# A change to a kernel

A Trainium2 kernel in Tile. Each change is traced through the code before it is run; then its result is given, and at the end why.

## The inputs

From the reference program:

~~~python
D_MODEL = 1024
BATCH = 1
SEQ = 128
DEPTH = 2
DEC_BATCH = 1
DEC_SEQ = 256
PAST_LEN = 128
GRID_W = 64
HEAD_DIM = 64
N_HEADS_A = 8
N_HEADS_B = 8
D_A = N_HEADS_A * HEAD_DIM
D_B = N_HEADS_B * HEAD_DIM
WIN_R = 8
WIN_C = 16
Q_BLK_C = 16
K_BAND_C = 32
N_HEADS_C = 8
DK_C = D_MODEL // N_HEADS_C
DV_C = D_MODEL // N_HEADS_C
D_C = N_HEADS_C * DK_C
D_IN_EVEN = 3 * D_A + 4 * D_B
D_IN_ODD = 5 * D_C
D_FF = ((8 * D_MODEL // 3 + 255) // 256) * 256
RET_CHUNK = 64
HGRN_CHUNK = 32
ROPE_BASE = 10000.0
EPS = 1e-6
MASK_NEG = -1e30
F_MIN = 1e-30
N_EVEN = (DEPTH + 1) // 2
N_ODD = DEPTH // 2
kernel_name = "hybrid_na_retention_hgrn2_diffusion_step"
F32 = jnp.float32
_drawn_inputs = setup_inputs
def setup_inputs(seed: int = 0) -> dict:
    key = jax.random.key(seed)
    ks = jax.random.split(key, 20)
    def nrm(k, shape, s):
        return jax.random.normal(k, shape, F32) * s
    ret_base = jnp.log(-jnp.log(1.0 - jnp.power(2.0, -5.0 - jnp.arange(N_HEADS_B, dtype=F32))))
    return {
        "x_prompt": nrm(ks[0], (BATCH, SEQ, D_MODEL), 1.0),
        "x_sample": nrm(ks[1], (DEC_BATCH, DEC_SEQ, D_MODEL), 1.0),
        "cache_kv": nrm(ks[2], (DEC_BATCH, N_EVEN, 2, N_HEADS_A, PAST_LEN, HEAD_DIM), 1.0),
        "state_ret": nrm(ks[3], (DEC_BATCH, N_EVEN, 2, N_HEADS_B, HEAD_DIM, HEAD_DIM), 0.5),
        "state_hgrn": nrm(ks[4], (DEC_BATCH, N_ODD, 2, N_HEADS_C, DK_C, DV_C), 0.5),
        "c": nrm(ks[5], (DEC_BATCH, D_MODEL), 1.0),
        "c_ctx": nrm(ks[6], (D_MODEL,), 1.0),
        "w_mod": nrm(ks[7], (DEPTH, D_MODEL, 6 * D_MODEL), 0.5 * D_MODEL ** -0.5),
        "b_mod": nrm(ks[8], (DEPTH, 6 * D_MODEL), 0.02),
        "norm_g": 1.0 + nrm(ks[9], (DEPTH, 4, D_MODEL), 0.02),
        "w_in_even": nrm(ks[10], (N_EVEN, D_MODEL, D_IN_EVEN), D_MODEL ** -0.5),
        "w_out_even": nrm(ks[11], (N_EVEN, D_A + D_B, D_MODEL), (D_A + D_B) ** -0.5),
        "rpb": nrm(ks[12], (N_EVEN, N_HEADS_A, 2 * WIN_R - 1, 2 * WIN_C - 1), 0.1),
        "ret_decay": ret_base + nrm(ks[13], (N_EVEN, 2, N_HEADS_B), 0.1),
        "w_in_odd": nrm(ks[14], (N_ODD, D_MODEL, D_IN_ODD), D_MODEL ** -0.5),
        "w_out_odd": nrm(ks[15], (N_ODD, D_C, D_MODEL), D_C ** -0.5),
        "hgrn_lb": nrm(ks[16], (N_ODD, 2, D_C), 1.0),
        "hgrn_gnorm": 1.0 + nrm(ks[17], (N_ODD, DV_C), 0.02),
        "w_ffn_in": nrm(ks[18], (DEPTH, D_MODEL, 2 * D_FF), D_MODEL ** -0.5),
        "w_ffn_out": nrm(ks[19], (DEPTH, D_FF, D_MODEL), D_FF ** -0.5),
    }
def setup_inputs(seed=0):
    import zlib
    import numpy as np
    out = dict(_drawn_inputs(seed))
    spreads = {}
    factors = {'state_hgrn': 37.3, 'rpb': 8.0, 'hgrn_gnorm': 64.0}
    for name, (base, spread) in spreads.items():
        noise = np.random.default_rng([zlib.crc32(name.encode()), seed]).standard_normal(out[name].shape)
        drawn = base * np.exp(spread * noise) if base else spread * noise
        out[name] = __import__('jax').numpy.asarray(drawn.astype(out[name].dtype))
    for name, factor in factors.items():
        out[name] = (out[name] * factor).astype(out[name].dtype)
    return out
~~~

## The kernel

This version passes the check below. Parts that the changes do not touch are left out, as marked.

~~~python
from collections import deque
from contextlib import ExitStack
import numpy as np
import concourse.bacc as bacc
import concourse.bass as bass
import concourse.tile as tile
from concourse import mybir
from concourse.bass_utils import run_bass_kernel_spmd
F32 = mybir.dt.float32
F32R = mybir.dt.float32r
U8 = mybir.dt.uint8
AF = mybir.ActivationFunctionType
ALU = mybir.AluOpType
AX = mybir.AxisListType
P = 128
D = 1024
KT = 8
NS = 256
NP = 128
NT = NS + NP
# ... lines 21 to 25 left out
WIN_R, WIN_C = 8, 16
# ... lines 27 to 36 left out
    return t.name, p0, p0 + dims[0][1], lo, hi + 1
class Op:
    __slots__ = ("eng", "call", "outs", "ins", "cost", "table")
    def __init__(self, eng, call, outs, ins, cost, table=None):
# ... lines 41 to 54 stand in the diff
    def spawn(self, gen, prio, late=0.0, margin=0.0):
        self.streams.append(Stream(gen, prio, late, margin))
    def deps(self, op):
        t = 0.0
# ... lines 59 to 62 left out
        for name, a, b, lo, hi in op.outs:
            for r in self.mem.get(name, ()):
                if r[0] < b and a < r[1] and r[2] < hi and lo < r[3]:
                    if r[4] > t and op.eng != "PE":
# ... lines 67 to 73 stand in the diff
        if op.eng == "SP":
            c["SP"] = t + 0.07
            end = c["DMA"] = max(t + 1.5, c["DMA"]) + op.cost
        else:
            cost = op.cost
# ... lines 79 to 86 stand in the diff
                if r[0] == a and r[1] == b and r[2] == lo and r[3] == hi:
                    r[5] = max(r[5], end)
                    break
            else:
                rs.append([a, b, lo, hi, 0.0, end])
        for name, a, b, lo, hi in op.outs:
            rs = self.mem.setdefault(name, [])
            rs[:] = [r for r in rs if not (a <= r[0] and r[1] <= b and lo <= r[2] and r[3] <= hi)]
            rs.append([a, b, lo, hi, end, 0.0])
        op.call()
    def advance(self, s):
        s.wait = None
        while True:
# ... lines 100 to 107 left out
            else:
                s.head = item if isinstance(item, tuple) else (item,)
                return True
    def run(self, until):
        while not until():
            moved = True
            while moved:
                moved = False
                for s in list(self.streams):
                    if s.head is None and (s.wait is None or s.wait()):
                        moved = True
                        if self.advance(s) is None:
                            self.streams.remove(s)
            best = key = None
            for s in self.streams:
                if s.head is None:
                    continue
                op = s.head[0]
                t = max(self.clock[op.eng], self.deps(op) + (s.margin if op.eng == "PE" else 0.0))
                late = s.late() if callable(s.late) else s.late
                prio = s.prio() if callable(s.prio) else s.prio
                k = (int((t + late) * 20), prio, t)
                if key is None or k < key:
                    best, key = s, k
            if best is None:
                if until():
                    return
                raise RuntimeError("no stream can go on")
            ops, best.head = best.head, None
            for op in ops:
                self.emit(op)
# ... lines 139 to 143 left out
class Build:
    def __init__(self, nc):
        self.nc = nc
    def mm(self, out, lhsT, rhs, start=True, stop=True):
        n = width(rhs)
        cost = n * (1 if rhs.dtype == F32R and n >= 256 else 4) / 2400
        cost *= {32: 0.3, 64: 0.56}.get(out.shape[0], 1.0)
        return Op("PE", lambda: self.nc.tensor.matmul(out, lhsT=lhsT, rhs=rhs, start=start, stop=stop),
                  [out], [lhsT, rhs], cost + 0.004)
    def transpose(self, out, in_, ident):
        return Op("PE", lambda: self.nc.tensor.transpose(out, in_, ident), [out], [in_], 0.11)
    def act(self, out, in_, func=AF.Copy, bias=None, scale=1.0, accum=None):
        kw = {"scale": scale}
        ins, outs = [in_], [out]
        if bias is not None:
            kw["bias"] = bias
            ins.append(bias)
        if not isinstance(scale, float):
            ins.append(scale)
        if accum is not None:
            kw["accum_out"] = accum
            outs.append(accum)
        table = None if func in (AF.Copy, AF.Identity, AF.Square) else func
        return Op("ACT", lambda: self.nc.scalar.activation(out, in_, func, **kw), outs, ins,
                  0.1 + width(in_) / 1200, table)
    def tt(self, out, a, b, op, pool=False):
        n = width(out)
        if pool:
            return Op("POOL", lambda: self.nc.gpsimd.tensor_tensor(out=out, in0=a, in1=b, op=op), [out], [a, b],
                      0.12 + n * 0.0021)
        return Op("DVE", lambda: self.nc.vector.tensor_tensor(out=out, in0=a, in1=b, op=op), [out], [a, b],
                  0.06 + n / 960)
    def ts(self, out, a, s1, op0, s2=None, op1=None):
        ins = [a] + [s for s in (s1, s2) if s is not None and not isinstance(s, float)]
        kw = {} if op1 is None else {"op1": op1}
        return Op("DVE", lambda: self.nc.vector.tensor_scalar(out=out, in0=a, scalar1=s1, scalar2=s2, op0=op0, **kw),
                  [out], ins, 0.19 + width(out) / 1920)
    def stt(self, out, a, s, b, op0, op1, accum=None):
        ins = [a, b] + ([] if isinstance(s, float) else [s])
        outs = [out] + ([] if accum is None else [accum])
        kw = {} if accum is None else {"accum_out": accum}
        return Op("DVE", lambda: self.nc.vector.scalar_tensor_tensor(out=out, in0=a, scalar=s, in1=b, op0=op0, op1=op1, **kw),
                  outs, ins, 0.1 + width(out) / 960)
    def copy(self, out, a):
        return Op("DVE", lambda: self.nc.vector.tensor_copy(out, a), [out], [a], 0.06 + width(out) / 960)
    def pcopy(self, out, a):
        return Op("POOL", lambda: self.nc.gpsimd.tensor_copy(out, a), [out], [a], 0.1 + width(out) * 0.0017)
    def recip(self, out, a):
        return Op("DVE", lambda: self.nc.vector.reciprocal(out, a), [out], [a], 0.1 + width(out) * 0.0065)
    def reduce_max(self, out, a):
        return Op("DVE", lambda: self.nc.vector.tensor_reduce(out=out, in_=a, axis=AX.X, op=ALU.max), [out], [a],
                  0.06 + width(a) / 960)
    def select(self, out, mask, data):
        return Op("DVE", lambda: self.nc.vector.copy_predicated(out, mask, data), [out], [mask, data, out],
                  0.06 + width(out) / 960)
    def zero(self, out):
        return Op("POOL", lambda: self.nc.gpsimd.memset(out, 0.0), [out], [], 0.1 + width(out) * 0.001)
    def dma(self, out, in_):
# ... lines 202 to 208 stand in the diff
def plan_kinner(ms, nk):
    flat = [(k, m) for m in ms for k in range(nk)]
    return [flat[i:i + 8] for i in range(0, len(flat), 8)]
PLAN_E1 = plan_kouter([4, 5, 6, 7, 0, 1], KT, 6)
# ... lines 213 to 228 left out
def pack(w, plans):
    K, M = w.shape
    t = w.reshape(K // P, P, M // P, P).transpose(0, 2, 1, 3)
    order = [km for plan in plans for chunk in plan for km in chunk]
    ks = np.array([k for k, _ in order])
    ms = np.array([m for _, m in order])
    t = t[ks, ms].reshape(-1, 8, P, P).transpose(0, 2, 1, 3)
    return np.ascontiguousarray(t).reshape(-1, P, 8 * P)
MOD_CHUNKS = ([(j, 8 + j) for j in range(8)]
# ... lines 238 to 248 stand in the diff
        t = w[l].reshape(D, 48, P)[:, list(MOD_CHUNKS[c])]
        if kind == "pe":
            out.append(t.reshape(KT, P, 256).transpose(1, 0, 2).reshape(P, 2048))
        else:
            out.append(t.transpose(2, 1, 0).reshape(P, 2048))
# ... lines 254 to 299 left out
    s, tt = i[:, None] % 64, i[None, :64]
# ... lines 301 to 306 left out
def bias_table(rpb):
# ... lines 308 to 310 left out
    ro = r[None, :] - r[:, None] + (WIN_R - 1)
# ... lines 312 to 318 left out
class Free:
    def __init__(self, items):
        self.q = deque(items)
    def take(self, n=1, keep=0):
        yield lambda: len(self.q) >= n + keep
        return [self.q.popleft() for _ in range(n)]
    def give(self, *items):
        self.q.extend(items)
class Bag:
    pass
# ... lines 329 to 333 left out
def emit_all(nc, tc, ctx, io, outs):
    cp = ctx.enter_context(tc.tile_pool(name="cp", bufs=1))
    pp = ctx.enter_context(tc.tile_pool(name="pp", bufs=1, space=bass.MemoryType.PSUM))
    M, I = Machine(), Build(nc)
    MUL, ADD, SUB = ALU.mult, ALU.add, ALU.subtract
    def sb(pool, name, shape, dtype=F32):
        return pool.tile([P] + list(shape), dtype, tag=name, name=name)
    banks = Free([sb(pp, f"bank{i}", [512]) for i in range(8)])
# ... lines 342 to 353 left out
    mod = [sb(cp, f"mod{l}", [48, 2]) for l in range(2)]
    eps, wz = sb(cp, "eps", [1]), sb(cp, "wz", [1])
    acc, rB = sb(cp, "acc", [NT]), sb(cp, "rB", [NT])
    rs = [sb(cp, f"rs{i}", [96]) for i in range(2)]
    scr = Free([sb(cp, f"scr{i}", [NT]) for i in range(6)])
    wb = Free([sb(cp, f"wb{i}", [2]) for i in range(8)])
    mraw = Free([sb(cp, f"mraw{i}", [2048]) for i in range(2)])
    mev = Free([sb(cp, "mev", [512])])
    W = Bag()
    W.raw = [sb(cp, f"wr{i}", [8, P]) for i in range(3)]
    W.hi = [sb(cp, f"wh{i}", [8, P], F32R) for i in range(3)]
    W.lo = [sb(cp, f"wl{i}", [8, P], F32R) for i in range(3)]
    W.order = [w[i] for w in (io["w_in_even"], io["w_out_even"], io["w_ffn_in"][0], io["w_ffn_out"][0],
                              io["w_in_odd"], io["w_out_odd"], io["w_ffn_in"][1], io["w_ffn_out"][1])
               for i in range(w.shape[0])]
    W.loaded = W.split = W.used = W.next = 0
    W.hungry = W.few = False
    W.norm = None
    def load_weights():
        for i, w in enumerate(W.order):
            yield lambda: W.split > i - 3
            yield lambda: start.loads >= (1, 2, 3, 5, 6, 7, 8)[min(i, 6)]
            yield I.dma(W.raw[i % 3], w.rearrange("p (t c) -> p t c", t=8))
            W.loaded = i + 1
    def split_weights():
        for i in range(len(W.order)):
            yield lambda: W.loaded > i and W.used > i - 3
            r, a, b = W.raw[i % 3], W.hi[i % 3], W.lo[i % 3]
            yield I.act(a, r)
            yield I.tt(b, r, a, SUB, pool=W.norm is not None and len(W.norm.hs) < KT)
            W.split = i + 1
# ... lines 385 to 391 stand in the diff
    start.loads = 0
    def load_mods():
        for i, (kind, l, ci) in enumerate(MOD_ORDER):
            r, = yield from mraw.take()
            yield I.dma(r, io["w_mod"][i])
            (mods.pe if kind == "pe" else mods.dve).append((l, ci, r))
            if i < KT:
                yield I.dma(x[:, i], io["xT"][:, i])
                start.loads = i + 1
    def mod_finish(l, ci, n, src):
        f0, f1 = MOD_CHUNKS[ci]
        if f1 - f0 == KT:
            base, j = f0 - f0 % KT, f0 % KT
            m = mod[l][:, base:base + 2 * KT].rearrange("p (f c) w -> p f c w", f=2)[:, :, j:j + n]
# ... lines 406 to 408 left out
            yield I.stt(mod[l][:, f1:f1 + n], mod[l][:, f1:f1 + n], 1.0, g, ADD, MUL)
        else:
            m, flat = mod[l][:, f0:f0 + 2 * n], src.rearrange("p c f w -> p (c f) w")
# ... lines 412 to 414 left out
        mods.done.update((l, c) for c in range(ci, ci + n))
    def mod_pe():
        for l, *chunks in MOD_PE:
            yield lambda: mods.n < mods.allow and (not W.few or mods.flying == 0 and W.norm.r1 is None)
            yield lambda: mods.pe and not W.hungry
            mods.flying += 1
            b, = yield from banks.take(1, 0 if mods.n < 8 or W.few else 2)
            for i in range(len(chunks)):
                yield lambda: len(mods.pe) > 0
                r = mods.pe.popleft()[2]
                rk = r.rearrange("p (k c) -> p k c", k=KT)
                for k0 in (0, 4):
# ... lines 427 to 433 stand in the diff
        e, = yield from mev.take()
        yield I.act(e[:, :256 * n], b[:, :256 * n])
        yield tuple(I.mm(b[:, 2 * i:2 * i + 2], e[:, P * i:P * i + P], sel) for i in range(2 * n))
        mev.give(e)
        yield from mod_finish(l, chunks[0], n, b[:, :4 * n].rearrange("p (c f w) -> p c f w", c=n, f=2))
        banks.give(b)
        mods.flying -= 1
# ... lines 441 to 464 stand in the diff
        if cols == NX:
            yield lambda: W.norm.began if eager else ready(0)
            W.hungry = not eager
            W.few = eager
# ... lines 469 to 471 left out
            W.hungry = False
        for chunk in plan:
            i = W.next
            W.next += 1
            yield lambda: W.split > i
            hi, lo = W.hi[i % 3], W.lo[i % 3]
            for t, (k, m) in enumerate(chunk):
# ... lines 479 to 484 left out
                yield (I.mm(o, hi[:, t], xh[:, k, :cols], first, False),
                       I.mm(o, hi[:, t], xl[:, k, :cols], False, False),
                       I.mm(o, lo[:, t], xh[:, k, :cols], False, last))
# ... lines 488 to 494 left out
        W.few = False
# ... lines 496 to 520 left out
    def apart(out, r):
        return I.tt(out, r.unsqueeze(1).to_broadcast([P, 4, 96]), mask, MUL)
    class Post:
# ... lines 524 to 527 left out
        def __call__(self, m, b):
# ... lines 529 to 540 left out
            for who, a, e in HALVES:
                yield I.ts(self.y(m)[:, a:e], ps[:, a:e], mod[self.l][:, f, who:who + 1], MUL)
            banks.give(b)
            if 0 < n < KT - 1:
                yield lambda: self.added >= 0
                yield I.tt(acc, acc, sq, ADD)
                scr.give(sq)
                self.added += 1
            self.stored.add(m)
    class Norm:
        def __init__(self, l, which, post, early):
            self.l, self.which, self.post = l, which, post
            self.x = self.e = self.used = 0
            self.el = self.h = 0
            self.hs = set()
            self.r2 = self.r1 = None
            self.began = False
            if post is None:
                M.spawn(self.loads(), 0)
            else:
                if early:
                    W.norm = self
# ... lines 563 to 569 stand in the diff
                    M.spawn(self.normed(par), 2)
        def loads(self):
            for j in range(KT):
                yield lambda: start.loads > j
                self.x = j + 1
        def chain(self):
# ... lines 576 to 579 left out
            yield lambda: self.post.added == KT - 2
            yield spread(ps, ones_d, acc, True, False)
            yield lambda: self.post.last is not None
            yield spread(ps, ones_d, self.post.last, False, True)
            scr.give(self.post.last)
            yield I.act(rs[0], ps, AF.Sqrt, bias=eps)
            banks.give(b)
            yield I.recip(rs[0], rs[0])
            b, = yield from banks.take()
            yield unspread(b[:, :NT], rs[0], bc1)
            self.r1 = b
        def update(self):
            yield lambda: self.r1 is not None
# ... lines 593 to 599 left out
        def squares(self):
            yield lambda: self.x > 0
            b, = yield from banks.take()
            for j in range(KT):
                yield lambda: self.x > j
                sq, = yield from scr.take()
                yield I.act(sq, x[:, j], AF.Square)
                yield spread(b[:, :96], ones_d, sq, j == 0, j == KT - 1)
                scr.give(sq)
            yield I.act(rs[1], b[:, :96], AF.Sqrt, bias=eps)
            banks.give(b)
            yield I.recip(rs[1], rs[1])
            b, = yield from banks.take()
            yield unspread(b[:, :NT], rs[1], bc1)
            yield I.act(rB, b[:, :NT])
            banks.give(b)
            self.r2 = True
# ... lines 617 to 633 left out
        def normed(self, par):
            for j in range(par, KT, 2):
# ... lines 636 to 639 left out
                for who, a, e in HALVES:
                    A, S = self.coef(j, who)
                    yield I.act(hh[:, j, a:e], t[:, a:e], AF.Identity, bias=S, scale=A)
                    yield I.ts(f[:, a:e], t[:, a:e], A, MUL, S, ADD)
                scr.give(t)
                yield I.tt(hl[:, j, :NT], f, hh[:, j, :NT], SUB)
                scr.give(f)
                self.hs.add(j)
        def use(self, k):
            self.used = k + 1
    def early_out(norm, b, out, factor=None):
        yield lambda: norm.r2 is not None
        w, = yield from wb.take()
        if factor is None:
            yield I.tt(out, b[:, :NT], rB, MUL)
            yield I.copy(w, b[:, NT:NX])
        else:
            yield I.stt(out, b[:, :NT], factor, rB, MUL, MUL)
# ... lines 658 to 660 left out
    L0 = Bag()
    ev = set()
    def open_l0(lp):
        L0.cse = sb(lp, "cse", [CE_W])
        L0.bc = L0.cse[:, E_BC:E_BC + 512].rearrange("p (g c) -> p g c", g=4)
# ... lines 666 to 680 stand in the diff
        yield I.dma(L0.ka[:, :, NS:NT], io["kcT"])
        yield I.dma(L0.vc, io["vc"])
        ev.add("ctx")
# ... lines 684 to 690 stand in the diff
        for d in range(2):
            yield I.ts(L0.kdec[:, :, d], L0.rdb[:, d], L0.cse[:, E_POS + d:E_POS + d + 1], MUL)
        yield I.act(L0.kdec, L0.kdec, AF.Exp)
        ev.add("ret")
    def load_bias():
        for h in range(8):
            b, = yield from L0.bias.take()
            yield I.dma(b, io["bias"][h])
            L0.biases.append(b)
    L0.biases = deque()
    def ev_e1(norm):
        def evac(m, b):
            if m < 4:
                w = yield from early_out(norm, b, L0.qa[:, m], 0.125)
                for who, a, e in HALVES:
                    yield I.act(L0.qa[:, m, a:e], L0.qa[:, m, a:e], AF.Identity, bias=w[:, who:who + 1])
                ev.add(("qa", m))
            else:
                z, = yield from scr.take()
                w = yield from early_out(norm, b, z)
                for (who, a, e), o in zip(HALVES, (0, NT)):
                    yield I.act(L0.ka[:, m - 4, o:o + e - a], z[:, a:e], AF.Identity, bias=w[:, who:who + 1])
                scr.give(z)
                ev.add(("ka", m - 4))
# ... lines 715 to 731 left out
    L0.attended = L0.exps = 0
    def attention(h):
        hp, j = h // 2, h % 2
        a, b = 64 * j, 64 * j + 64
        qa, ka = L0.qa, L0.ka
        res, = yield from L0.heads.take()
        s, mx, sm = res
        yield lambda: "ctx" in ev and ("qa", hp) in ev and ("ka", hp) in ev and len(L0.biases) > 0
        bias = L0.biases.popleft()
        b0, b1 = yield from banks.take(2)
        yield (I.mm(b0[:, :NT], qa[a:b, hp, 0:P], ka[a:b, hp, :NT]),)
        yield (I.mm(b0[:, NT:512], qa[a:b, hp, NS:NT], ka[a:b, hp, NT:512]),)
        yield (I.mm(b1[:, :NT], qa[a:b, hp, P:NS], ka[a:b, hp, :NT]),)
        yield I.tt(s[:, 0:NT], b0[:, :NT], bias[:, 0], ADD)
        yield I.reduce_max(mx[:, 2:3], b0[:, NT:512])
        yield I.tt(s[:, NT:768], b1[:, :NT], bias[:, 1], ADD)
        banks.give(b1)
        L0.bias.give(bias)
        yield I.reduce_max(mx[:, 0:2], s[:, :768].rearrange("p (t c) -> p t c", t=2))
        yield I.ts(mx, mx, -1.0, MUL)
        yield I.act(s[:, 768:896], b0[:, NT:512], AF.Exp, bias=mx[:, 2:3], accum=sm[:, 2:3])
        banks.give(b0)
        for tb in range(2):
            t = s[:, NT * tb:NT * tb + NT]
            yield I.act(t, t, AF.Exp, bias=mx[:, tb:tb + 1], accum=sm[:, tb:tb + 1])
        L0.exps += 1
        yield I.recip(sm, sm)
        for c0, c1, n in ((0, NT, 0), (NT, 768, 1), (768, 896, 2)):
            yield I.ts(s[:, c0:c1], s[:, c0:c1], sm[:, n:n + 1], MUL)
        pt, = yield from L0.pt.take()
        b0, b1 = yield from banks.take(2)
        for kb in range(2):
            for tb in range(2):
                c = NT * tb + P * kb
                yield I.transpose(b0[:, 256 * kb + P * tb:256 * kb + P * tb + P], s[:, c:c + P], ident)
        yield I.act(pt[:, :512], b0)
        banks.give(b0)
        for n, c in enumerate((256, NT + 256, 768)):
            yield I.transpose(b1[:, P * n:P * n + P], s[:, c:c + P], ident)
        yield I.act(pt[:, 512:], b1[:, :NT])
        banks.give(b1)
# ... lines 773 to 779 stand in the diff
        pts = [L0.ptof[2 * hp + j] for j in range(2)]
        o, = yield from banks.take()
        for kb in range(3):
            yield tuple(I.mm(o[64 * j:64 * j + 64, :NS],
                             (L0.vc if kb == 2 else L0.va[:, kb])[:, 64 * (2 * hp + j):64 * (2 * hp + j) + 64],
                             pts[j][:, 256 * kb:256 * kb + 256], kb == 0, kb == 2) for j in range(2))
        yield tuple(I.mm(o[64 * j:64 * j + 64, NS:NT], L0.va[:, 2, 64 * (2 * hp + j):64 * (2 * hp + j) + 64],
                         pts[j][:, 768:896]) for j in range(2))
        L0.pt.give(*pts)
        yield I.act(L0.qa[:, hp], o[:, :NT])
        banks.give(o)
        L0.attended += 1
# ... lines 792 to 798 stand in the diff
        b, = yield from banks.take()
        yield I.transpose(b[:, :P], k[:, NS:NT], ident)
        yield I.tt(kd, b[:, :P].rearrange("p (j c) -> p j c", j=2).unsqueeze(2).to_broadcast([P, 2, 2, 64]),
                   L0.kdec[:, 2 * hp:2 * hp + 2].unsqueeze(3).to_broadcast([P, 2, 2, 64]), MUL)
        yield tuple(I.mm(b[:, P + 64 * j:P + 64 * j + 64], kd[:, j].rearrange("p a b -> p (a b)"),
                         vb[:, 2, 64 * (2 * hp + j):64 * (2 * hp + j) + 64]) for j in range(2))
        yield I.act(st, b[:, P:NS])
        yield I.dma(outs["sret"][:, P * hp:P * hp + P], st)
        lat = qk[:, hp, :, :NS]
        yield tuple(I.mm(b[:, NS * n:NS * n + NS], L0.perm, qk[:, hp, n, :NS]) for n in range(2))
        wide = lambda o: cse[:, o:o + NS].unsqueeze(1).to_broadcast([P, 2, NS])
        yield I.tt(ro, b.rearrange("p (n t) -> p n t", n=2), wide(E_SIN), MUL)
        banks.give(b)
        yield I.tt(lat, lat, wide(E_COS), MUL)
        yield I.tt(lat, lat, ro, ADD)
        for d, e0 in ((0, E_TF), (1, E_TB)):
            yield I.act(qd[:, d], cse[:, e0:e0 + NS], AF.Exp, scale=L0.rdp[:, hp, d:d + 1])
# ... lines 816 to 826 stand in the diff
            yield I.tt(dt[:, P:2 * P], dt[:, P:2 * P], ident, ADD)
            b, = yield from banks.take()
# ... lines 829 to 842 stand in the diff
        L0.ret.give(res)
        ev.add(("ob", hp))
    def retention_norm():
        yield lambda: ("ob", 0) in ev
        b, = yield from banks.take()
        for hp in range(4):
            yield lambda: ("ob", hp) in ev
            sq, = yield from scr.take()
            yield I.act(sq, L0.qk[:, hp, 0], AF.Square)
            yield spread(b[:, :96], L0.ones[:, hp], sq, hp == 0, hp == 3)
            scr.give(sq)
# ... lines 854 to 864 stand in the diff
            yield I.tt(q, q, L0.sg[:, hp], MUL)
# ... lines 866 to 871 stand in the diff
        ev.add("silu")
    def attention_out():
        yield lambda: L0.attended == 4
        for j in range(4):
# ... lines 876 to 878 left out
            L0.oh.add(j)
    L0.oh, L0.free = set(), 0
    F = Bag()
    F.open = -1
    def open_ffn(l, fp):
        F.gh, F.gl = sb(fp, f"gh{l}", [FT, NT], F32R), sb(fp, f"gl{l}", [FT, NT], F32R)
        F.s = Free([sb(fp, f"fs{l}{i}", [NT]) for i in range(4)])
        F.y = sb(fp, f"fy{l}", [KT, NT])
        F.sl, F.done, F.open = {}, set(), l
    def gated(j, s):
# ... lines 889 to 891 left out
        F.done.add(j)
    def ev_ffn(l, norm):
        first = set(m for c in PLAN_FI1 for _, m in c)
# ... lines 895 to 933 left out
        L1.rr = sb(lp, "rr1", [4, 96])
        L1.bc = sb(lp, "bc1", [4, P])
# ... lines 936 to 943 left out
    L1.heads, L1.v_in, L1.on, L1.oh, L1.free, L1.sig = {}, [set(), set()], set(), set(), 0, 0
# ... lines 945 to 1007 left out
    def mixer(j):
        yield lambda: j in L1.got and len(L1.got[j]) == 3
        q, T1, kk = gate = L1.heads[j]
        res, = yield from L1.work.take()
        XY, XN, ZW, st0, at, ac, TA, TB = res
# ... lines 1013 to 1076 left out
        yield I.ts(qx[:, 0], XY[:, 1, P:NS], Tc[:, 0, 0:1], MUL)
        yield I.ts(qx[:, 1], XY[:, 1, 0:P], Tc[:, 1, 1:2], MUL)
        yield (I.transpose(b[:, NS:NS + P], XY[:, 0, NS:NT], ident), I.transpose(b[:, NS + P:512], ZW[:, 0, NS:NT], ident))
        yield I.act(kt, b[:, NS:512].rearrange("p (b t) -> p b t", b=2))
        yield lambda: len(L1.v_in[j // 4]) == 3
        yield tuple(I.mm(b[:, P * d:P * d + P], kt[:, d], vt(2)) for d in range(2))
        fs = kt
        yield I.act(fs, b[:, :NS].rearrange("p (b t) -> p b t", b=2))
        banks.give(b)
        yield I.dma(outs["shg"][j], fs)
        po, = yield from banks.take()
        A_, B_, C_ = po[:, 0:P], po[:, P:NS], po[:, NS:NT]
        yield (I.mm(A_, vt(0), at[:, 0], True, False), I.mm(A_, vt(1), ax[:, 1], False, False),
               I.mm(A_, st0[:, 0], ZW[:, 1, 0:P], False, False), I.mm(A_, st0[:, 1], qx[:, 1], False, True))
        yield (I.mm(B_, vt(1), at[:, 1], True, False), I.mm(B_, vt(0), ax[:, 0], False, False),
               I.mm(B_, st0[:, 0], qx[:, 0], False, False), I.mm(B_, st0[:, 1], ZW[:, 1, P:NS], False, True))
        yield I.mm(C_, vt(2), at[:, 2])
        sq, = yield from scr.take()
        yield I.act(sq, po[:, :NT], AF.Square)
        yield I.act(L1.o[:, j], po[:, :NT])
        yield spread(po[:, NT:NT + 96], ones128[:, j % 4], sq)
        scr.give(sq)
        yield lambda: "l1" in ev
        yield I.tt(L1.ss[j // 4], L1.ss[j // 4], po[:, NT:NT + 96], ADD)
        banks.give(po)
# ... lines 1102 to 1108 stand in the diff
        yield I.act(ss, ss, AF.Sqrt, bias=eps)
        yield I.recip(ss, ss)
        yield apart(L1.rr, ss)
        for j in range(4 * g, 4 * g + 4):
            b, = yield from banks.take()
            yield I.mm(b[:, :NT], L1.bc[:, j % 4], L1.rr.rearrange("p g c -> p (g c)"))
            yield I.stt(L1.o[:, j], L1.o[:, j], L1.gnm[:, 0:1], b[:, :NT], MUL, MUL)
            banks.give(b)
            L1.on.add(j)
    def ev_g(m, b):
        j = m - 32
        s, = yield from scr.take()
# ... lines 1121 to 1125 left out
        scr.give(s)
        L1.og.add(j)
    L1.og = set()
    def hgrn_out():
        for j in range(KT):
# ... lines 1131 to 1133 left out
            L1.oh.add(j)
    norms = {}
    def ready_early(n):
        return lambda k: norms[n].el > k
    def ready(n):
# ... lines 1139 to 1145 stand in the diff
        yield from gemm(PLAN_E3, KT, ok, ev_even, keep=4)
        yield from gemm(PLAN_E4, KT, ok, ev_even, keep=4)
        yield lambda: L0.attended == 4
        def last_g(k):
            L0.free = k + 1
# ... lines 1151 to 1160 stand in the diff
        yield from gemm(PLAN_O3, KT, ready(2), ev_head(norms[2]), keep=3)
        def last_g1(k):
            L1.free = k + 1
# ... lines 1164 to 1170 stand in the diff
    def ffn_products(l, norm, n):
        yield from gemm(PLAN_FI1, KT, ready_early(n), ev_ffn(l, norm), cols=NX, used=norm.use, keep=0, eager=True)
        yield from gemm(PLAN_FI2, KT, ready(n), ev_ffn(l, norm), keep=2)
        post = Post(l, 1, lambda m: F.y[:, m])
        yield from gemm(PLAN_FO, FT, lambda k: k in F.done, post, xh=F.gh, xl=F.gl, keep=2)
        if l == 0:
            norms[2] = Norm(1, 0, post, True)
        else:
            M.spawn(final(post), 0)
    def final(post):
        n = norms[4] = Norm(1, 1, post, False)
        for j in range(KT):
            yield lambda: n.x > j
            yield I.dma(outs["y"][:, j], x[:, j])
        ev.add("stored")
    nc.gpsimd.memset(eps, EPS)
    nc.gpsimd.memset(sc, 0.0)
    nc.sync.dma_start(cT, io["cT"])
    nc.sync.dma_start(ca, io["ca"])
    nc.scalar.activation(sc[:, :, 0:2], cT, AF.Silu)
# ... lines 1191 to 1205 stand in the diff
    M.spawn(mod_pe(), mod_prio, mod_late)
    with tc.tile_pool(name="l0", bufs=1) as lp:
        open_l0(lp)
        norms[0] = Norm(0, 0, None, True)
        M.spawn(products(), 5)
        def rest():
# ... lines 1212 to 1223 stand in the diff
            yield lambda: all(("ka", i) in ev for i in range(4)) and len(L0.va_in) == 3
# ... lines 1225 to 1241 stand in the diff
        open_ffn(1, fp)
        M.run(lambda: "stored" in ev)
def kernel(x_prompt, x_sample, cache_kv, state_ret, state_hgrn, c, c_ctx, w_mod, b_mod, norm_g,
           w_in_even, w_out_even, rpb, ret_decay, w_in_odd, w_out_odd, hgrn_lb, hgrn_gnorm,
# ... lines 1246 to 1252 left out
    s0r = np.zeros((P, 4, 2, P), np.float32)
    for hp in range(4):
        for j in range(2):
            for d in range(2):
                s0r[64 * j:64 * j + 64, hp, d, 64 * j:64 * j + 64] = sr[d, 2 * hp + j]
    rd = np.asarray(ret_decay)[0]
    rdp = np.repeat(rd.reshape(2, 4, 2).transpose(2, 1, 0), 64, axis=0)
    arrays = {
# ... lines 1261 to 1263 left out
        "cB": A(np.broadcast_to(np.stack([np.asarray(c_ctx), np.asarray(c)[0]])[None], (P, 2, D))),
# ... lines 1265 to 1284 left out
    io = {n: nc.dram_tensor(f"in_{n}", a.shape, mybir.dt.from_np(a.dtype), kind="ExternalInput").ap()
# ... lines 1286 to 1297 left out
~~~

## The check

Each version is built for the chip and then run in the instruction-level simulator with its race detector on. The run must end, and the outputs must be finite and agree with the reference within bounds. A version can fail by a data race, a semaphore race, a deadlock, NaN or inf, wrong values, a read of memory that it has not written, or a refusal by the build. The simulator fills memory that was never written with NaN and refuses most reads of bytes that still belong to an earlier tile. Tile gives a tile its slot at its first write; tiles of one tag take their slots in the order in which the code first writes them, while other ready work may be reordered; a deadlock over slots is found when the kernel is built. The race detector takes semaphore waits and drains, with what follows from them, as order. Queue order serves between TensorE's matmuls and transposes, except in the row-tile case below; on another engine it does not order a compute instruction's write after an earlier compute instruction's read, whatever the distance. It also counts as data races, when nothing orders them, two engines on one PSUM bank and 32-partition quadrant, reads included; two matmuls from different row tiles of one tiling mode into one bank and quadrant; and two Pool instructions in which different Q7 cores both read or both write the same 16 partitions, the cores being counted from each operand's start partition. A wait on an engine's compute instruction covers its earlier compute instructions. Most reads of SBUF or PSUM bytes last written under another tensor's name are refused, padding included.

## Change 1, to the kernel above

~~~diff
--- before.py
+++ after.py
@@ -41,14 +41,27 @@
         self.eng, self.call, self.cost, self.table = eng, call, cost, table
         self.outs = [region(a) for a in outs]
         self.ins = [region(a) for a in ins]
-LATENCY = {"PE": 0.17, "DVE": 0.16, "ACT": 0.2, "POOL": 0.2, "SP": 0.5}
+M_SQ = 0.5
+M_ATT = 0.0
+M_RET = 0.25
+M_MIX = 0.0
+M_RN = 0.0
+M_HN = 0.0
+M_MOD = 0.5
+P_ATT = 3.0
+P_RET = 3.5
+SPLIT_LATE = 2.0
+MOD_LATE = 0.3
+LEAVE = {"PE": 0.2, "DVE": 0.13, "ACT": 0.14, "POOL": 0.08, "SP": 0.9}
+COLD = 16.0
+ARRIVE = {"PE": 0.15, "DVE": 0.0, "ACT": 0.0, "POOL": 0.05, "SP": 0.0}
 class Stream:
     def __init__(self, gen, prio, late, margin):
         self.gen, self.prio, self.late, self.margin = gen, prio, late, margin
         self.head = self.wait = None
 class Machine:
     def __init__(self):
-        self.clock = {"PE": 0.0, "DVE": 0.0, "ACT": 0.0, "POOL": 0.0, "SP": 0.0, "DMA": 2.0}
+        self.clock = {"PE": 0.0, "DVE": 0.0, "ACT": 0.0, "POOL": 0.0, "SP": 0.0, "DMA": 2.8}
         self.mem = {}
         self.streams = []
         self.table = None
@@ -67,7 +80,7 @@
                         t = r[4]
                     if r[5] > t:
                         t = r[5]
-        return t
+        return t + ARRIVE[op.eng]
     def emit(self, op):
         c = self.clock
         t = max(c[op.eng], self.deps(op))
@@ -79,8 +92,10 @@
             if op.table is not None and op.table != self.table:
                 self.table = op.table
                 cost += 1.3
+            if op.eng == "PE" and t < COLD:
+                cost *= 2
             end = c[op.eng] = t + cost
-        end += LATENCY[op.eng]
+        end += LEAVE[op.eng]
         for name, a, b, lo, hi in op.ins:
             rs = self.mem.setdefault(name, [])
             for r in rs:
@@ -202,7 +217,7 @@
         here = [a for a in (out, in_) if a.space != bass.MemoryType.DRAM]
         n = 4 * width(here[0]) * here[0].shape[0]
         return Op("SP", lambda: self.nc.sync.dma_start(out, in_), here if out is here[0] else [],
-                  here if in_ is here[0] else [], n / 345e3)
+                  here if in_ is here[0] else [], n / 355e3)
 def plan_kouter(ms, nk, n=4):
     flat = [(k, m) for g in range(0, len(ms), n) for k in range(nk) for m in ms[g:g + n]]
     return [flat[i:i + 8] for i in range(0, len(flat), 8)]
@@ -238,11 +253,14 @@
               + [(16 + 2 * j, 17 + 2 * j) for j in range(4)]
               + [(24 + j, 32 + j) for j in range(8)]
               + [(40 + 2 * j, 41 + 2 * j) for j in range(4)])
-MOD_ORDER = ([("pe", 0, c) for c in range(22)]
+MOD_ORDER = ([("pe", 0, c) for c in range(8)]
+             + [o for i in range(6) for o in (("pe", 0, 8 + i), ("dve", 0, 14 + i))]
+             + [("pe", 0, 20), ("pe", 0, 21)]
              + [("dve", 0, c) for c in (22, 23)]
              + [("dve", 1, c) for c in list(range(0, 8)) + list(range(10, 20)) + [22, 23]]
              + [("pe", 1, c) for c in (8, 9, 20, 21)])
-MOD_PE = [(0, c) for c in range(8)] + [(0, c, c + 1) for c in range(8, 22, 2)] + [(1, 8, 9), (1, 20, 21)]
+MOD_PE = [(0, c) for c in range(8)] + [(0, c, c + 1) for c in (8, 10, 12, 20)] + [(1, 8, 9), (1, 20, 21)]
+MOD_DVE = [6, 22]
 def pack_mod(w):
     out = []
     for kind, l, c in MOD_ORDER:
@@ -385,7 +403,7 @@
     def split_prio():
         return 1 if W.split - W.used < 2 else 6
     def split_late():
-        return 0.0 if W.split - W.used < 2 else 2.0
+        return 0.0 if W.split - W.used < 2 else SPLIT_LATE
     mods = Bag()
     mods.done, mods.pe, mods.dve, mods.allow = set(), deque(), deque(), 8
     start = Bag()
@@ -427,7 +445,7 @@
                     yield tuple(I.mm(b[32 * g:32 * g + 32, 256 * i:256 * i + 256], sc[:, k0 + g], rk[:, k0 + g], k0 == 0, k0 == 4)
                                 for g in range(4))
                 mraw.give(r)
-            M.spawn(mod_pe_out(l, chunks, b), 2)
+            M.spawn(mod_pe_out(l, chunks, b), 2, margin=M_MOD)
             mods.n += len(chunks)
     def mod_pe_out(l, chunks, b):
         n = len(chunks)
@@ -441,24 +459,30 @@
     def mod_late():
         if mods.n < 8:
             return 0.0
-        if 8 <= mods.n < 20 and mods.n - 8 < 12 * (W.used - 6) / 18 - 1:
+        if 8 <= mods.n < 14 and mods.n - 8 < 6 * (W.used - 6) / 18 - 1:
             return 0.0
-        return 0.3
+        return MOD_LATE
     def mod_prio():
         return 4 if mod_late() == 0.0 else 9
-    def mod_dve():
-        yield lambda: mods.sb is not None
-        for n in range(len([1 for o in MOD_ORDER if o[0] == "dve"])):
+    def mod_dve(phase, b):
+        yield I.dma(b.sb, io["cB"])
+        yield I.act(b.sb, b.sb, AF.Silu)
+        for n in range(MOD_DVE[phase]):
             yield lambda: len(mods.dve) > 0
             l, ci, r = mods.dve.popleft()
-            a = mods.acc[n % 2]
+            a = b.acc[n % 2]
             for f in range(2):
                 for who in range(2):
-                    yield I.stt(mods.scr, r[:, 1024 * f:1024 * f + 1024], 1.0, mods.sb[:, who], MUL, MUL, a[:, f, who:who + 1])
+                    yield I.stt(b.scr, r[:, 1024 * f:1024 * f + 1024], 1.0, b.sb[:, who], MUL, MUL, a[:, f, who:who + 1])
             mraw.give(r)
             yield from mod_finish(l, ci, 1, a.unsqueeze(1))
-        mods.dve_over = True
-    mods.n, mods.sb, mods.dve_over, mods.flying = 0, None, False, 0
+        mods.over.add(phase)
+    def dve_buffers(pool, n):
+        b = Bag()
+        b.sb, b.scr = sb(pool, f"msb{n}", [2, 1024]), sb(pool, f"mscr{n}", [1024])
+        b.acc = [sb(pool, f"macc{n}{i}", [2, 2]) for i in range(2)]
+        return b
+    mods.n, mods.over, mods.flying = 0, set(), 0
     def gemm(plan, nk, ready, evac, xh=hh, xl=hl, cols=NT, used=None, keep=2, prio=2, eager=False):
         held, seen, count = {}, {}, {}
         ms = len(set(m for chunk in plan for _, m in chunk))
@@ -563,7 +587,7 @@
                 M.spawn(self.chain(), 0)
                 M.spawn(self.update(), 0)
             if early:
-                M.spawn(self.squares(), 1, margin=0.5 if post else 0.0)
+                M.spawn(self.squares(), 1, margin=M_SQ if post else 0.0)
                 M.spawn(self.early_hi(), 0)
                 M.spawn(self.early_lo(), -1)
                 for par in range(2):
@@ -666,15 +690,14 @@
         L0.ones = L0.cse[:, E_O64:E_O64 + P].rearrange("p (n c) -> p n c", n=4)
         L0.perm = L0.cse[:, E_PERM:E_PERM + P]
         L0.qa, L0.ka, L0.va = sb(lp, "qa", [4, NT]), sb(lp, "ka", [4, 512]), sb(lp, "va", [3, 512])
-        L0.vc, L0.s0 = sb(lp, "vc", [512]), sb(lp, "s0", [4, 2, P])
+        L0.vc, L0.mod = sb(lp, "vc", [512]), dve_buffers(lp, 0)
         L0.qk, L0.vb = sb(lp, "qk", [4, 2, NT]), sb(lp, "vb", [3, 512])
         L0.rdp, L0.rdb, L0.kdec = sb(lp, "rdp", [4, 2]), sb(lp, "rdb", [2, 8]), sb(lp, "kdec", [8, 2])
-        L0.rr = sb(lp, "rr", [4, 96])
         L0.heads = Free([(sb(lp, f"as{i}", [896]), sb(lp, f"mx{i}", [3]), sb(lp, f"sm{i}", [3])) for i in range(2)])
         L0.bias = Free([sb(lp, f"bias{i}", [2, NT]) for i in range(2)])
-        L0.pt = Free([sb(lp, f"pt{i}", [896]) for i in range(3)])
-        L0.ret = Free([tuple(sb(lp, f"{n}{i}", s) for n, s in (("kd", [2, 2, 64]), ("st", [P]), ("ro", [2, NS]), ("qd", [2, NS]),
-                                                               ("at", [2, NS]), ("ap", [P]))) for i in range(2)])
+        L0.pt = Free([sb(lp, f"pt{i}", [896]) for i in range(2)])
+        L0.ret = Free([tuple(sb(lp, f"{n}{i}", s) for n, s in (("s0", [2, P]), ("kd", [2, 2, 64]), ("ro", [2, NS]), ("qd", [2, NS]),
+                                                               ("at", [2, NS]))) for i in range(2)])
         L0.y0, L0.y1 = L0.ka.rearrange("p a b -> p (a b)")[:, :4 * NT].rearrange("p (a b) -> p a b", a=4), L0.qk[:, :, 0]
         L0.sg = L0.va.rearrange("p a b -> p (a b)").rearrange("p (a b) -> p a b", a=4)
     def setup_l0():
@@ -684,7 +707,6 @@
         yield I.dma(L0.cse, io["cse"])
         yield I.dma(L0.rdp, io["rdp"])
         yield I.dma(L0.rdb, io["rdb"])
-        yield I.dma(L0.s0, io["s0r"])
         for t in (L0.rdp, L0.rdb):
             yield I.act(t, t, AF.Exp)
             yield I.ts(t, t, -1.0, MUL)
@@ -773,7 +795,7 @@
         L0.heads.give(res)
         L0.ptof[h] = pt
         if h % 2 == 1:
-            M.spawn(attended(hp), 3)
+            M.spawn(attended(hp), 3, margin=M_ATT)
     L0.ptof = {}
     def attended(hp):
         yield lambda: 2 * hp in L0.ptof and len(L0.va_in) == 3
@@ -792,7 +814,10 @@
     L0.va_in, L0.vb_in = set(), set()
     def retention(hp):
         res, = yield from L0.ret.take()
-        kd, st, ro, qd, at, ap_ = res
+        s0, kd, ro, qd, at = res
+        st = at[:, 0, :P]
+        yield I.dma(s0, io["s0r"][:, hp])
+        ap_, ats = kd.rearrange("p a b c -> p (a b c)").rearrange("p (a b) -> p a b", a=2), (ro, at)
         yield lambda: "ret" in ev and ("qb", hp) in ev and ("kb", hp) in ev and len(L0.vb_in) == 3
         qk, vb, cse = L0.qk, L0.vb, L0.cse
         q, k = qk[:, hp, 0], qk[:, hp, 1]
@@ -816,11 +841,13 @@
         yield I.tt(qd, qd, q[:, :NS].unsqueeze(1).to_broadcast([P, 2, NS]), MUL)
         po, = yield from banks.take()
         for d in range(2):
-            yield I.mm(po[:, :NS], L0.s0[:, hp, d], qd[:, d], d == 0, False)
+            yield I.mm(po[:, :NS], s0[:, d], qd[:, d], d == 0, False)
+        dts = []
         for j in range(2):
             h = 2 * hp + j
             a, e = 64 * j, 64 * j + 64
             dt, = yield from scr.take()
+            dts.append(dt)
             yield I.ts(dt, cse[:, E_DP:E_DP + NT], L0.rdb[:, 0, h:h + 1], MUL)
             yield I.stt(dt, cse[:, E_DM:E_DM + NT], L0.rdb[:, 1, h:h + 1], dt, MUL, ADD)
             yield I.act(dt, dt, AF.Exp)
@@ -829,14 +856,19 @@
             for n, s_ in ((0, 1), (1, 0)):
                 yield I.mm(b[:, NS * n:NS * n + NS], k[a:e, P * s_:P * s_ + P], q[a:e, :NS])
             for n in range(2):
-                yield I.tt(at[:, n], b[:, NS * n:NS * n + NS], dt[:, P * n:P * n + NS], MUL)
-            yield I.mm(b[:, :P], k[a:e, NS:NT], q[a:e, NS:NT])
-            yield I.tt(ap_, b[:, :P], dt[:, P:2 * P], MUL)
+                yield I.tt(ats[j][:, n], b[:, NS * n:NS * n + NS], dt[:, P * n:P * n + NS], MUL)
             banks.give(b)
-            scr.give(dt)
-            for n, s_ in ((0, 1), (1, 0)):
-                yield I.mm(po[a:e, :NS], vb[:, s_, 64 * h:64 * h + 64], at[:, n], False, n == 1)
-            yield I.mm(po[a:e, NS:NT], vb[:, 2, 64 * h:64 * h + 64], ap_)
+        b, = yield from banks.take()
+        for j in range(2):
+            yield I.mm(b[:, P * j:P * j + P], k[64 * j:64 * j + 64, NS:NT], q[64 * j:64 * j + 64, NS:NT])
+        for j in range(2):
+            yield I.tt(ap_[:, j], b[:, P * j:P * j + P], dts[j][:, P:2 * P], MUL)
+        banks.give(b)
+        scr.give(*dts)
+        head = lambda b, j: vb[:, b, 64 * (2 * hp + j):64 * (2 * hp + j) + 64]
+        for n, s_ in ((0, 1), (1, 0)):
+            yield tuple(I.mm(po[64 * j:64 * j + 64, :NS], head(s_, j), ats[j][:, n], False, n == 1) for j in range(2))
+        yield tuple(I.mm(po[64 * j:64 * j + 64, NS:NT], head(2, j), ap_[:, j]) for j in range(2))
         L0.exps += 1
         yield I.act(q, po[:, :NT])
         banks.give(po)
@@ -854,11 +886,13 @@
         yield I.act(rs[0], b[:, :96], AF.Sqrt, bias=eps)
         banks.give(b)
         yield I.recip(rs[0], rs[0])
-        yield apart(L0.rr, rs[0])
+        t, = yield from scr.take()
+        rr = t.rearrange("p (g c) -> p g c", g=4)
+        yield apart(rr, rs[0])
         yield lambda: "silu" in ev
         for hp in range(4):
             b, = yield from banks.take()
-            yield I.mm(b[:, :NT], L0.bc[:, hp], L0.rr.rearrange("p g c -> p (g c)"))
+            yield I.mm(b[:, :NT], L0.bc[:, hp], t)
             q = L0.qk[:, hp, 0]
             yield I.tt(q, q, b[:, :NT], MUL)
             banks.give(b)
@@ -866,6 +900,7 @@
             yield I.act(hh[:, 4 + hp, :NT], q)
             yield I.tt(hl[:, 4 + hp, :NT], q, hh[:, 4 + hp, :NT], SUB)
             L0.oh.add(4 + hp)
+        scr.give(t)
     def gate_out():
         yield lambda: all(("gb", i) in ev for i in range(4))
         yield I.act(L0.sg, L0.sg, AF.Silu)
@@ -1102,7 +1137,7 @@
         L1.work.give(res)
         L1.mixed[j // 4] += 1
         if L1.mixed[j // 4] == 4:
-            M.spawn(head_norm(j // 4), 2)
+            M.spawn(head_norm(j // 4), 2, margin=M_HN)
     L1.mixed = [0, 0]
     def head_norm(g):
         ss = L1.ss[g]
@@ -1139,7 +1174,7 @@
         return lambda k: k in norms[n].hs
     def products():
         yield from gemm(PLAN_E1, KT, ready_early(0), ev_e1(norms[0]), cols=NX, used=norms[0].use, keep=0)
-        mods.allow = 20
+        mods.allow = 14
         yield from gemm_tok(PLAN_E2, ready(0), L0.va, L0.va_in)
         ok = ready(0)
         yield from gemm_tok(PLAN_E5, ok, L0.vb, L0.vb_in)
@@ -1151,10 +1186,10 @@
         yield from gemm(PLAN_E6, KT, ok, ev_even, keep=4, used=last_g)
         post = Post(0, 0, lambda m: (L0.y0 if m < 4 else L0.y1)[:, m % 4])
         yield from gemm(PLAN_OUT, KT, lambda k: k in L0.oh, post, keep=1)
-        mods.allow = 22
+        mods.allow = 16
         norms[1] = Norm(0, 1, post, True)
         yield from ffn_products(0, norms[1], 1)
-        mods.allow = 24
+        mods.allow = 18
         yield from gemm(PLAN_O1, KT, ready_early(2), ev_head(norms[2]), cols=NX, used=norms[2].use, keep=0, eager=True)
         for g in range(2):
             yield from gemm_tok(PLAN_O2[g], ready(2), L1.v[:, g], L1.v_in[g])
@@ -1164,7 +1199,7 @@
         yield from gemm(PLAN_O4, KT, ready(2), ev_g, used=last_g1, keep=4)
         post = Post(1, 0, lambda m: L1.y[:, m])
         yield from gemm(PLAN_OUT, KT, lambda k: k in L1.oh, post, keep=1)
-        mods.allow = 26
+        mods.allow = 20
         norms[3] = Norm(1, 1, post, True)
         yield from ffn_products(1, norms[3], 3)
         ev.add("end")
@@ -1191,15 +1226,6 @@
     nc.gpsimd.dma_start(bmod, io["b_mod"])
     nc.gpsimd.dma_start(gn, io["norm_g"])
     nc.gpsimd.dma_start(cb, io["cb"])
-    def dve_setup(fp):
-        mods.scr = sb(fp, "mscr", [1024])
-        mods.acc = [sb(fp, f"macc{i}", [2, 2]) for i in range(2)]
-        s = sb(fp, "msb", [2, 1024])
-        def go():
-            yield I.dma(s, io["cB"])
-            yield I.act(s, s, AF.Silu)
-            mods.sb = s
-        M.spawn(go(), 2)
     M.spawn(load_mods(), 3)
     M.spawn(load_weights(), 2)
     M.spawn(split_weights(), split_prio, split_late)
@@ -1212,12 +1238,13 @@
             yield lambda: W.used >= 4
             M.spawn(setup_l0(), 3)
             M.spawn(load_bias(), 4)
+            M.spawn(mod_dve(0, L0.mod), 8)
         M.spawn(rest(), 3)
         for h in range(8):
-            M.spawn(attention(h), 3 + 0.01 * h)
+            M.spawn(attention(h), P_ATT + 0.01 * h, margin=M_ATT)
         for hp in range(4):
-            M.spawn(retention(hp), 3.5 + 0.01 * hp)
-        M.spawn(retention_norm(), 2.5)
+            M.spawn(retention(hp), P_RET + 0.01 * hp, margin=M_RET)
+        M.spawn(retention_norm(), 2.5, margin=M_RN)
         M.spawn(attention_out(), 2.5)
         M.spawn(gate_out(), 2.5)
         def stores():
@@ -1225,17 +1252,16 @@
             yield I.dma(outs["ka"], L0.ka[:, :, NT:512])
             yield I.dma(outs["va"], L0.va[:, 2])
         M.spawn(stores(), 4)
-        M.run(lambda: 1 in norms and norms[1].x == KT)
+        M.run(lambda: 1 in norms and 0 in mods.over and norms[1].x == KT)
     with tc.tile_pool(name="f0", bufs=1) as fp:
         open_ffn(0, fp)
-        dve_setup(fp)
-        M.spawn(mod_dve(), 8)
-        M.run(lambda: 2 in norms and mods.dve_over and norms[2].x == KT)
+        M.spawn(mod_dve(1, dve_buffers(fp, 1)), 8)
+        M.run(lambda: 2 in norms and 1 in mods.over and norms[2].x == KT)
     with tc.tile_pool(name="l1", bufs=1) as lp:
         open_l1(lp)
         M.spawn(setup_l1(), 2)
         for j in range(8):
-            M.spawn(mixer(j), 3 + 0.01 * j)
+            M.spawn(mixer(j), 3 + 0.01 * j, margin=M_MIX)
         M.spawn(hgrn_out(), 2)
         M.run(lambda: 3 in norms and norms[3].x == KT)
     with tc.tile_pool(name="f1", bufs=1) as fp:
~~~

### Trace

1. The hunks in order.
- Constants, `LEAVE`, `ARRIVE`, `COLD`, `deps`, `emit`, `dma` cost, `split_late`, every `margin=`: the Python scheduler's cost model, so emission order only.
- `MOD_ORDER`, `MOD_PE`, `MOD_DVE`: layer-0 chunks 14 to 19 move from PE to DVE; touches the two `mraw` tiles.
- `mod_late`, `mod_dve`, `dve_buffers`: two phases, tags `msb`, `mscr`, `macc` in pools `l0` and `f0`.
- `open_l0`, `setup_l0`: shared `s0`, `rr`, `st`, `ap` and one `pt` go; `s0` becomes a per-set tile; DVE buffers are added.
- `retention`: `st` aliases `at`, `ap_` aliases `kd`, `ats = (ro, at)`; the prompt scores of both heads go into one bank; the `po` matmuls are paired.
- `retention_norm`: `rr` comes from `scr`.
- `mods.allow` 14, 16, 18, 20; spawns and `M.run` conditions.

2. Mod counts. `MOD_ORDER` holds 8+6+2+4 = 20 "pe" entries. `MOD_PE` holds 8 singles, pairs (8,9), (10,11), (12,13), (20,21) and two layer-1 pairs: 20 chunks, in the order of the loads. The "dve" entries are 6, then 2+20 = 22, matching `MOD_DVE = [6, 22]`. `mods.n` runs 8, 14, 16, 18, 20 and meets each `mods.allow`. Chunks 14 to 19 of `MOD_CHUNKS` are (26,34) to (31,39), so `f1 - f0 == KT`; with `n = 1` this is the branch that ("dve", 1, 0..7) takes. `pack_mod` lays out by `kind`.

3. Can `mraw` run dry? After the first eight chunks the loads are pe8, dve14, pe9, dve15. pe8 waits for `mods.allow = 14`, set after `PLAN_E1`. dve14 is freed by `mod_dve(0, ...)`, spawned at `W.used >= 4`, with no dependence on `mod_pe`. Inside a pair, `mraw.give(r)` follows each chunk, so pe8's tile is back before pe9 is awaited. After dve19 come pe20 and pe21, which wait for allow 16; phase 0 has all six chunks by then, so `0 in mods.over` is reachable. `b.sb` is written by the DMA before the Silu, and `a[:, f, who:who + 1]` fills all four accumulator elements before `mod_finish`.

4. Space in `l0`, bytes per partition. Added: `msb0` 8192, `mscr0` 4096, `macc` 32 before padding, total 12320. Removed: `s0` 4096, `rr` 1536, one `pt` 3584, and per set `st` 512 + `ap` 512 − new `s0` 1024 = 0, total 9216. Net growth is about 3.1 KiB. Shapes of several tiles are left out, so the total cannot be formed.

5. Two `pt` tiles: can two even heads hold both? `L0.heads` has two sets, given back only after `pt` is taken. Head 0 takes `pt0` and releases its set to head 2. Head 1 started alongside head 0 and needs only the second bias, while head 2 must run its whole softmax at a lower priority, so head 1 reaches `L0.pt.take()` first. Later pairs: heads 2 and 3 wait with both sets, and `attended(0)` returns two tiles together, one for each. Only an unusual emission order would stall this.

6. Aliases in `retention`. `kd` is last read by the state matmuls and then rewritten as `ap_` (256 floats both ways). `ro` is last read by `I.tt(lat, lat, ro, ADD)` and rewritten as `ats[0]`. `st = at[:, 0, :P]` is written by ACT, read by the `sret` DMA, and overwritten at `j = 1` by `I.tt(ats[j][:, n], ...)`. Each view keeps its tile's name, so Tile sees a write after a read and places the wait. `s0` is loaded straight after `L0.ret.take()`, before its matmuls, and on reuse waits for them as readers of the same tile.

7. `scr` pressure. Each retention stream now holds two tiles, two streams four of six; `retention_norm` holds one. A stream holding `po` and both `dt` needs one more bank. Holders such as `ev_e1` take a bank and then a `scr` tile, but retention starts only after `qb`, `kb` and `vb`, past `PLAN_E1`; the code of `ev_even` is left out. With two tiles spare, a cycle is unlikely.

8. The prompt scores. The new lines are `I.mm(b[:, P * j:P * j + P], k[64 * j:64 * j + 64, NS:NT], q[64 * j:64 * j + 64, NS:NT])` for `j` in 0, 1.
- j = 0: operands on partitions 0–63, K = 64, M = 128, output partitions 0–127, columns 0–127 of bank `b`.
- j = 1: operands on partitions 64–127, K = 64, M = 128, output partitions 0–127, columns 128–255 of the same `b`.
The Trainium skill, "TensorE: Matmul & The Clock Gate", takes the row tile from the operands' start partition, so these are row tiles 0 and 64 of one tiling mode, and both write all four quadrants of one bank. The Trainium skill, "PSUM — Partial Sum Buffer", states that different row tiles must not access one bank at the same time, and that disjoint columns do not help.

9. Does anything order the two? Before the change, each `j` took its own bank, the prompt matmul followed DVE reads of it, and `banks.give(b)` came after the last DVE read; the next row tile to use that bank waited on DVE, which had waited on the earlier matmuls. Now both DVE reads `I.tt(ap_[:, j], b[...], ...)` come after both matmuls. The inputs of the j = 1 matmul are `k` and `q`, last written by `I.tt(lat, lat, ro, ADD)` well before. Its wait on the bank's previous reader precedes the j = 0 matmul too. Tile gives these two TensorE writes queue order only, and the check does not accept queue order across row tiles of one tiling mode in one bank and quadrant. The two are separate yields, so another stream's matmul may fall between them; that would order them only if it waited on an engine that had itself waited on the j = 0 matmul or a later one. The j = 1 matmul is ready as soon as the first is emitted, and the pair occurs for hp = 0, 1, 2, 3; such a chain in all four gaps is improbable. The pair is an unordered bank conflict.

10. Remaining PSUM accesses. The paired `po` matmuls have K = 128 and write partitions 0–63 and 64–127: different column tiles and quadrants, which is allowed. Flags: `d == 0` starts all quadrants over columns 0–255, both `n` trips accumulate, and the start on `po[..., NS:NT]` clears bits only after the last accumulation, leaving data intact. In step 8 the second start clears the first output's bits, and nothing accumulates there. `t` in `retention_norm` is 384 = 4 × 96 floats, written by `apart` before the four matmuls and given back after them.

11. Weighing. Build-time risks are the 3.1 KiB growth and a scheduler stall over `pt`, `scr` or `mraw`; each is possible and none is shown by the printed lines. The values trace correctly. The two row-tile matmuls into one bank lack an ordering wait on nearly every schedule, first in `retention(0)`. The forecast is a data race reported there.

Verdict before the run: it fails with a data race (chance of passing: 6 in 100).

### Result

The version failed with a data race.

~~~text
PsumBankConflict: PSUM bank conflict (core 0): PE WRITE(bank2_65) and the earlier PE WRITE(bank2_65) both use PSUM bank 2, partitions 0-31, and nothing orders them: the earlier instruction is PE instruction #747 and engine PE is only synchronized with PE instructions through #736. PSUM collision: two Tensor Engine matmuls from different row tiles (stationary operands at SBUF partitions 0 and 64, tiling mode 64x128) write the same PSUM bank quadrant (partitions 0-127 and 0-127) without ordering. The PE array runs different row tiles of one tiling mode concurrently; on trn2 this is NRT error 1004 (PSUM_COLLISION) at 4 or more fp32 columns per matmul and silently wrong sums at 1-2 columns.
Prior Instruction I-1374 :  PE Matmult out=[dt.float32@bank2_65_set:[[512, 128], [1, 128]]] in=[dt.float32@qk_134_set+256:[[3072, 64], [1, 128]], dt.float32@qk_134_set+640:[[3072, 64], [1, 128]]] start_tensor_calc=True stop_tensor_calc=True tile_size=(64, 128) tile_position=(0, 0) 
Current Instruction I-1376 :  PE Matmult out=[dt.float32@bank2_65_set+128:[[512, 128], [1, 128]]] in=[dt.float32@qk_134_set+196864:[[3072, 64], [1, 128]], dt.float32@qk_134_set+197248:[[3072, 64], [1, 128]]] start_tensor_calc=True stop_tensor_calc=True tile_size=(64, 128) tile_position=(64, 0)  update:S[PE_49]+=2
~~~

## Trying a fix

Steps 8 and 9 found this. I-1374 and I-1376 are the hp = 0 prompt scores for j = 0 and j = 1: offsets 256 and 196864 = 64 × 3072 + 256 give row tiles 0 and 64, both writing `bank2_65`. PE is synchronized only through #736, before #747. Taking a bank inside each j trip supplies separate banks, or a DVE wait on reuse.

~~~diff
--- before.py
+++ after.py
@@ -859,10 +859,9 @@
                 yield I.tt(ats[j][:, n], b[:, NS * n:NS * n + NS], dt[:, P * n:P * n + NS], MUL)
             banks.give(b)
-        b, = yield from banks.take()
         for j in range(2):
-            yield I.mm(b[:, P * j:P * j + P], k[64 * j:64 * j + 64, NS:NT], q[64 * j:64 * j + 64, NS:NT])
-        for j in range(2):
-            yield I.tt(ap_[:, j], b[:, P * j:P * j + P], dts[j][:, P:2 * P], MUL)
-        banks.give(b)
+            b, = yield from banks.take()
+            yield I.mm(b[:, :P], k[64 * j:64 * j + 64, NS:NT], q[64 * j:64 * j + 64, NS:NT])
+            yield I.tt(ap_[:, j], b[:, :P], dts[j][:, P:2 * P], MUL)
+            banks.give(b)
         scr.give(*dts)
         head = lambda b, j: vb[:, b, 64 * (2 * hp + j):64 * (2 * hp + j) + 64]
~~~

Each prompt score now has its own bank, released after its DVE read. If j = 1 gets the same bank, its matmul waits for that read, which waited for j = 0. At most one bank besides `po` is held, as before. Space is unchanged, and the run already got past the build. The remaining risks are a different emission order, one more wait for a bank while two `scr` tiles are held, and a later fault this one hid; all look small. Chance of passing: 86 in 100.

The patched version passed the check.

The run confirms that with one bank per `j` trip the pair is ordered or lies in different banks, and that no second fault was hidden; the patched version was not run on a chip. The patch cures the fault. It gives up the shared bank, with its single take and give for both prompt scores. The paired `po` matmuls, the aliases and the new mod order stay.

## Why change 1 failed

The rule that decides the case stands in the message and in the Trainium skill, "PSUM — Partial Sum Buffer": two matmuls from different row tiles of one tiling mode may not write one bank and quadrant at once, and software must order them. Before the change a DVE read and `banks.give(b)` closed each trip before the other row tile took a bank.

On the chip the fault is real too: that page reports error 1004 from 4 fp32 columns per matmul, and these write 128.

The trace in hindsight. Steps 8 and 9 decided it. Step 8 holds, and so does the conclusion of step 9, but one sentence of step 9 is false: `I.tt(lat, lat, ro, ADD)` writes only columns `:NS` of `qk[:, hp]`, while the prompt matmuls read columns `NS:NT`. Those columns were written earlier, before `retention` passed its wait for `("qb", hp)` and `("kb", hp)`, in `ev_even`, whose code is left out. The inputs therefore still give the j = 1 matmul no wait on the j = 0 one. The runs settle that the build accepted the growth of step 4 (12320 − 9216 = 3104 bytes before padding, nearer 3.0 KiB than the 3.1 KiB given there) and that the Python scheduler did not stall over `mraw`, `pt` or `scr` (steps 3, 5, 7). The patched version keeps the aliases `ats` and `ap_` of step 6 and the paired `po` matmuls of step 10, and it passed with them. Step 2 rested on a partly left-out `mod_finish`, step 4 on left-out shapes, step 7 on the left-out `ev_even`, and step 5 on a guess at emission order.

To carry over. When a change gathers matmuls into one PSUM bank, read the start partition of each one's operands and its K and M: K = 64 slices at partitions 0 and 64, both with M = 128, are different row tiles of one tiling mode, and where their outputs share a quadrant of the bank, disjoint columns do not separate them. Check that the second matmul has a wait that follows the first, such as a wait on a DVE read of the first result, or that the two write different banks or different quadrants.
